# A change to a kernel

A Trainium2 kernel in Tile. Each change is traced through the code before it is run; then its result is given, and at the end why.

## The inputs

From the reference program:

~~~python
D_MODEL = 1024
BATCH = 1
SEQ = 512
DEPTH = 1
HEAD_DIM = 64
D_MIX = D_MODEL
GDN_HEADS = (D_MIX // 2) // HEAD_DIM
GDN_WIDTH = GDN_HEADS * HEAD_DIM
SWA_Q_HEADS = (D_MIX - GDN_WIDTH) // HEAD_DIM
SWA_KV_HEADS = 2
SWA_GROUP = SWA_Q_HEADS // SWA_KV_HEADS
SWA_WIDTH = SWA_Q_HEADS * HEAD_DIM
SWA_KV_WIDTH = SWA_KV_HEADS * HEAD_DIM
WINDOW = 128
CONV_WIDTH = 4
CHUNK = 64
D_FF = ((8 * D_MODEL // 3 + 255) // 256) * 256
PROJ_WIDTH = 4 * GDN_WIDTH + 2 * GDN_HEADS + SWA_WIDTH + 2 * SWA_KV_WIDTH
EPS = 1e-6
N_META = 16
N_BRANCH = 4
POOL_WINDOWS = (2, 4, 8, 16)
POOL_GROUP = 64
POOL_W = POOL_GROUP * 4
MLA_HEADS = 8
QK_NOPE = 64
QK_ROPE = 32
V_DIM = 64
Q_RANK = 256
KV_RANK = 128
ROPE_THETA = 10000.0
MLA_W = MLA_HEADS * V_DIM
Q_BLOCK = 128
CONF_W = 256
CONF_K = 31
SC_W = 256
SC_K = 3
IN_W = sum(IN_SPLITS)
_drawn_inputs = setup_inputs
def setup_inputs(seed=0):
    out = dict(first_inputs(seed))
    for name, value in second_inputs(seed + 1).items():
        if name != "x":
            out[name + "_2"] = value
    return out
def setup_inputs(seed=0):
    import zlib
    import numpy as np
    out = dict(_drawn_inputs(seed))
    spreads = {}
    factors = {'q_norm_w': 3.929,
     'k_norm_w': 4.373,
     'gate_bias_2': 8.0,
     'pool_scale_2': 19.297,
     'q_norm_g_2': 8.0,
     'kv_norm_g_2': 8.0,
     'conf_dw_b_2': 6.435,
     'conf_ln_g_2': 23.499,
     'conf_ln_b_2': 50.204,
     'sinks': 4.001}
    for name, (base, spread) in spreads.items():
        noise = np.random.default_rng([zlib.crc32(name.encode()), seed]).standard_normal(out[name].shape)
        drawn = base * np.exp(spread * noise) if base else spread * noise
        out[name] = __import__('jax').numpy.asarray(drawn.astype(out[name].dtype))
    for name, factor in factors.items():
        out[name] = (out[name] * factor).astype(out[name].dtype)
    return out
~~~

## The kernel

This version passes the check below. Parts that the changes do not touch are left out, as marked.

~~~python
from contextlib import ExitStack
import numpy as np
import concourse.bass as bass
import concourse.tile as tile
from concourse import mybir
F32 = mybir.dt.float32
F32R = mybir.dt.float32r
I32 = mybir.dt.int32
AF = mybir.ActivationFunctionType
ALU = mybir.AluOpType
AX = mybir.AxisListType
PSUM = bass.MemoryType.PSUM
P = 128
T = 512
D = 1024
KD = 8
NB = 4
NOSYNC = mybir.DependencyInfo(mybir.DependencyClass.NoSync, mybir.DependencyReason.DATA)
# ... lines 19 to 26 stand in the diff
OUT_AT = ("qkT", "Kt", "Z", "kT", "Vt", "Z")
FFN_W_AT = (0, 1, 5, 7)
STAT_AT = (2, 4)
HEADS_AT = (1, 2, 3, 5, 8, 11, 13, 15)
# ... lines 31 to 34 left out
Z2 = ("ckv", "cq", "ga", "a", "pv", "sc", "sx", "bg", "pg", "cg", "sg", "mg", "gl")
# ... lines 36 to 47 left out
for _n, _w in (("ident", 128), ("negq", 128), ("tri", 128), ("negm", 128), ("lev", 128), ("dist", 256),
# ... lines 49 to 73 left out
def _rope():
    inv = (1.0 / (10000.0 ** (np.arange(0, 32, 2, dtype=np.float32) / np.float32(32)))).astype(np.float32)
# ... lines 76 to 86 left out
def _pack(inp):
    f = {k: np.asarray(v) for k, v in inp.items()}
    def tiles(w, cols=None):
# ... lines 90 to 104 left out
    order = []
# ... lines 106 to 122 left out
    cs = lambda o, n: [r(o + P * i, o + P * i + P) for i in range(n)]
# ... lines 124 to 151 left out
    def put(n, m):
        v[:, VEC[n]:VEC[n] + m.shape[1]] = m
    put("c", cols(f["c"][0]))
    put("b_ada", cols(f["b_ada"][0]))
    put("norm1", cols(f["norm1_w"][0]))
    put("norm2", cols(f["norm2_w"][0]))
    put("pre", cols(f["pre_norm_g_2"][0]))
    cw = f["conv_w"][0][:, 0, :].reshape(4, 12, P)
    put("conv", cw.transpose(2, 1, 0).reshape(P, 48))
    two = lambda u: np.concatenate([u, u])[:, None]
    put("gdnw", two(f["gdn_norm_w"][0]))
    put("qw", two(f["q_norm_w"][0]))
    put("kw", two(f["k_norm_w"][0]))
    put("gbias", cols(f["gate_bias_2"][0]))
    put("pscale", cols(f["pool_scale_2"][0]))
    put("qg", cols(f["q_norm_g_2"][0]))
    put("kvg", cols(f["kv_norm_g_2"][0]))
    put("cdw", f["conf_dw_w_2"][0].reshape(31, 2, P).transpose(2, 1, 0).reshape(P, 62))
    put("cdb", cols(f["conf_dw_b_2"][0]))
    put("lng", cols(f["conf_ln_g_2"][0]))
    put("lnb", cols(f["conf_ln_b_2"][0]))
    put("scw", f["sc_dw_w_2"][0].reshape(3, 2, P).transpose(2, 1, 0).reshape(P, 6))
# ... lines 174 to 177 left out
class Halves:
    def __init__(self, a, b):
        self.t = (a, b)
    def __getitem__(self, idx):
        k = idx[1]
# ... lines 183 to 189 stand in the diff
    const = pool("const")
    res = pool("res")
    wp = pool("wp")
    hm = pool("hm")
    st = pool("st")
    ps = pool("ps", space=PSUM)
    banks = {"mm": (0, 1, 2, 3), "g": (4, 5), "sm": (6, 7), "inv": (0, 1, 2), "rec": (4,), "so": (5,),
             "swa": (3, 7), "po": (6,), "out": (0, 1, 2)}
    turns = {}
    def psum(stream="mm"):
        i = turns[stream] = turns.get(stream, -1) + 1
        t = banks[stream][i % len(banks[stream])]
        return ps.tile([P, 512], F32, tag=f"b{t}", name=f"ps_{stream}")
# ... lines 203 to 205 left out
    def xtile(k):
        return res.tile([P, T], F32, name=f"x{k}", tag=f"x{k}")
    xT = [xtile(k) for k in range(KD)]
    S.dma_start(out=vec, in_=A["vec"])
    for k in range(KD):
        nc.sync.dma_start(out=xT[k], in_=A["xT"][k])
# ... lines 212 to 216 left out
    G.memset(ones, 1.0)
    def vc(name, i=0):
        return vec[:, VEC[name] + i:VEC[name] + i + 1]
    def cc(name, w, o=0):
        if CST[name] < NCB:
            return cst[:, CST[name] + o:CST[name] + o + w]
        return csta[:, CST[name] - NCB + o:CST[name] - NCB + o + w]
    ident = cc("ident", P)
    def load_w(ap, split=True, n=8, eng=V, into=None):
        raw = wp.tile([P, 8, P], F32, tag="raw", name="raw", bufs=3)
# ... lines 227 to 230 left out
        S.activation(out=hi[:, 0:n, :], in_=raw[:, 0:n, :], func=AF.Copy)
        eng.tensor_tensor(out=lo[:, 0:n, :], in0=raw[:, 0:n, :], in1=hi[:, 0:n, :].bitcast(F32), op=ALU.subtract)
        return hi, lo
    def split(src, hi, lo, scale=None, eng=V):
        S.activation(out=hi, in_=src, func=AF.Copy, scale=1.0 if scale is None else scale)
# ... lines 236 to 240 left out
        S.activation(out=t, in_=t, func=AF.Copy, scale=s)
    def mm3(dst, w, wk, x, first=True, last=True):
# ... lines 243 to 249 left out
    S.activation(out=ct, in_=c0, func=AF.Tanh, scale=0.5)
    V.scalar_tensor_tensor(out=cact, in0=ct, scalar=1.0, in1=c0, op0=ALU.add, op1=ALU.mult)
    V.tensor_scalar(out=cact, in0=cact, scalar1=0.5, scalar2=None, op0=ALU.mult)
    mod = const.tile([P, 48], F32, name="mod")
    def gemv(how, acc, views, after=None):
        n = acc.shape[1]
        for k, src in enumerate(views):
            c = cact[:, k:k + 1]
            if how == "V":
                if k == 0:
                    ins = V.tensor_scalar(out=acc, in0=src, scalar1=c, scalar2=None, op0=ALU.mult)
                    if after is not None:
                        tc.add_manual_dep(ins.ins, after.ins.name, NOSYNC, reason="order")
# ... lines 263 to 266 left out
            else:
                S.activation(out=src, in_=src, func=AF.Copy, scale=c)
                G.tensor_tensor(out=acc, in0=acc, in1=src, op=ALU.add)
    early = []
    def early_slots():
        for tag, n in (("qkT", 8), ("Z", 8), ("Kt", 1), ("Vt", 1), ("kT", 4), ("qT", 4)):
            if n == 1:
                t = gp.tile([P, 4, T], F32, tag=tag, name="ada")
                early.extend(t[:, i, :] for i in range(4))
            else:
                early.extend(gp.tile([P, T], F32, tag=tag, name="ada", bufs=n) for _ in range(n))
    def ada1_load(k):
        raws = []
        for i in range(4):
            t = early.pop(0)
            nc.sync.dma_start(out=t, in_=A["ada1"][k, i])
            raws.append(t)
        return raws
    def adaln1(k, how, raws, after=None):
        views = [raws[kk // 2][:, kk % 2 * 2 * P:kk % 2 * 2 * P + 2 * P] for kk in range(KD)]
        pt = psum("sm")
        if how == "E":
# ... lines 289 to 292 left out
        else:
            acc = accp.tile([P, T], F32, tag="acc", name="acc", bufs=2)[:, 0:2 * P]
            gemv(how, acc, views, after)
# ... lines 296 to 302 stand in the diff
            raws = ring()
            w = 2 * T // len(raws)
            for n, raw in enumerate(raws):
                nc.sync.dma_start(out=raw, in_=src[:, n * w:(n + 1) * w])
# ... lines 307 to 312 stand in the diff
        c = 16 + 4 * g
        for j in range(4):
# ... lines 315 to 320 stand in the diff
        p_ = t.shape[0]
        yt = st.tile([P, 32], F32, tag="rsy" + sfx, name="rsy", bufs=2)
        zt = st.tile([P, 32], F32, tag="rsz" + sfx, name="rsz", bufs=2)
        y, z = yt[0:p_, 0:w], zt[0:p_, 0:w]
        V.tensor_scalar(out=y.bitcast(I32), in0=t.bitcast(I32), scalar1=1, scalar2=None, op0=ALU.logical_shift_right)
        V.tensor_scalar(out=y.bitcast(I32), in0=y.bitcast(I32), scalar1=-1.0, scalar2=float(0x5F3759DF),
                        op0=ALU.mult, op1=ALU.add)
# ... lines 328 to 331 left out
    def work(w=T):
        return st.tile([P, TM], F32, tag="work", name="work", bufs=4)[:, 0:w]
    def rms_stat(tiles, n, width=T, scratch=work):
        acc = st.tile([P, T], F32, tag="sqacc", name="sqacc")
        S.activation(out=acc[:, 0:width], in_=tiles[0], func=AF.Square)
# ... lines 337 to 341 left out
        pt = psum("sm")
        for b in range(nb):
            w = min(P, width - b * P)
            ins = E.matmul(pt[0:w, b:b + 1], acc[:, b * P:b * P + w], ones[:, 0:1], start=True, stop=True)
        w = min(P, width)
        rs = st.tile([P, NB], F32, tag="rs", name="rs", bufs=2)
        V.tensor_scalar(out=rs[0:w, 0:nb], in0=pt[0:w, 0:nb], scalar1=1.0 / n, scalar2=EPS, op0=ALU.mult, op1=ALU.add)
        rsqrt(rs[0:w, 0:nb], nb)
        return rs, ins
    def rms_spread(rs, width=T):
        bc = psum("g")
        for b in range(-(-width // P)):
            w = min(P, width - b * P)
            ins = E.matmul(bc[:, b * P:b * P + w], rs[0:w, b:b + 1].to_broadcast([w, P]), ident[0:w, 0:w],
                           start=True, stop=True)
        return bc, ins
    def rms_bc(tiles, n, width=T):
# ... lines 359 to 361 left out
        V.scalar_tensor_tensor(out=a, in0=mod[:, sc:sc + 1], scalar=1.0, in1=w, op0=ALU.add, op1=ALU.mult)
        t1 = work()
        V.tensor_tensor(out=t1, in0=xt, in1=bc, op=ALU.mult)
        S.activation(out=t1, in_=t1, func=AF.Identity, scale=a, bias=mod[:, sh:sh + 1])
        split(t1, hh, hl)
    gp = pool("gp")
    gs = pool("gs")
    sw = pool("sw")
    early_slots()
    raws, fw = [], []
    def first_w(i):
        if i == 0:
            raw = wp.tile([P, 8, P], F32, tag="raw", name="raw", bufs=3)[:, :, 0:64]
            nc.sync.dma_start(out=raw, in_=A["gab"])
            w = sw.tile([P, 8, 64], F32R, tag="sc", name="wgab", bufs=2)
# ... lines 377 to 381 left out
        raw = load_w(A["win"][FIRST[i] - 1], split=False)
# ... lines 383 to 413 left out
        for w, pt in zip(fw[1:], fp[1:]):
            mm3(pt, w, [k], [h[k]], first=k == 0, last=k == KD - 1)
    started = dict(zip(FIRST, fp))
    def spare_w(i):
        raw = load_w(A["win"][i - 1], split=False)
        parts = []
        for n in range(2):
            a_, b_ = [gp.tile([P, T], F32R, tag="qkT", name="wfirst", bufs=8) for _ in range(2)]
# ... lines 422 to 429 left out
        pt = psum()
        mm3(pt, w, range(KD), h)
        return pt
    def g2k(tag, bufs=1, dt=F32):
        return gp.tile([P, T], dt, tag=tag, name=tag, bufs=bufs)
# ... lines 435 to 437 left out
    pt = proj(0)
    gab = xtile(0)
    S.activation(out=gab[0:64, :], in_=pt[0:64, :], func=AF.Copy)
    pt = psum("sm")
# ... lines 442 to 446 left out
    S.activation(out=gsum, in_=ptv[:, :, 0:16], func=AF.Copy)
    V.tensor_tensor(out=gsum, in0=ptv[:, :, 32:48], in1=gsum, op=ALU.add)
    b8 = lambda ap: ap.rearrange("p (b h) -> p b h", b=NB)
    r8 = lambda ap: ap.rearrange("p (o h) -> p o h", o=1).to_broadcast([P, NB, 8])
    xa, mn, ea, z, z2, po, ga, beta = [sp[:, i, :] for i in range(8)]
    V.tensor_tensor(out=b8(xa), in0=gsum[:, :, 0:8], in1=r8(rows[:, 0:8]), op=ALU.add)
    S.activation(out=b8(beta), in_=gsum[:, :, 8:16], func=AF.Tanh, scale=0.5)
    V.tensor_scalar(out=beta, in0=beta, scalar1=0.5, scalar2=0.5, op0=ALU.mult, op1=ALU.add)
    V.tensor_scalar(out=mn, in0=xa, scalar1=-1.0, scalar2=None, op0=ALU.mult)
    V.tensor_tensor(out=mn, in0=mn, in1=xa, op=ALU.min)
    S.activation(out=ea, in_=mn, func=AF.Exp)
    V.tensor_scalar(out=z, in0=ea, scalar1=2.0, scalar2=None, op0=ALU.add)
    V.reciprocal(out=z, in_=z)
    V.tensor_tensor(out=z, in0=z, in1=ea, op=ALU.mult)
    V.tensor_tensor(out=z2, in0=z, in1=z, op=ALU.mult)
    V.tensor_scalar(out=po, in0=z2, scalar1=1.0 / 17, scalar2=None, op0=ALU.mult)
    for d in (15, 13, 11, 9, 7, 5, 3):
        V.scalar_tensor_tensor(out=po, in0=po, scalar=1.0 / d, in1=z2, op0=ALU.add, op1=ALU.mult)
    V.scalar_tensor_tensor(out=po, in0=po, scalar=1.0, in1=z, op0=ALU.add, op1=ALU.mult)
    V.tensor_scalar(out=xa, in0=xa, scalar1=0.0, scalar2=None, op0=ALU.max)
    V.scalar_tensor_tensor(out=po, in0=po, scalar=2.0, in1=xa, op0=ALU.mult, op1=ALU.add)
    al = gs.tile([P, 8], F32, name="al")
    S.activation(out=al, in_=rows[:, 8:16], func=AF.Exp)
    V.scalar_tensor_tensor(out=b8(ga), in0=b8(po), scalar=-1.0, in1=r8(al), op0=ALU.mult, op1=ALU.mult)
    pt = psum("sm")
    E.matmul(pt[:, 0:32], cc("tri", P), ga, start=True, stop=True)
    gcol = gs.tile([P, 32], F32, name="gcol")
    V.tensor_copy(out=gcol, in_=pt[:, 0:32])
    egc = gs.tile([P, 32], F32, name="egc")
    S.activation(out=egc, in_=gcol, func=AF.Exp)
    pt = psum("sm")
    E.matmul(pt[:, 0:32], ones, ga, start=True, stop=True)
    kdx = gs.tile([P, 32], F32, name="kdx")
    V.tensor_tensor(out=kdx, in0=pt[:, 0:32], in1=gcol, op=ALU.subtract)
    S.activation(out=kdx, in_=kdx, func=AF.Exp)
    dec = gs.tile([P, 4, 4], F32, name="dec")
    for e in range(2):
        S.activation(out=dec[64 * e:64 * e + 64, :, :].rearrange("p q b -> p b q"),
                     in_=pt[64 * e:64 * e + 64, 0:32].rearrange("p (b q e) -> p b q e", b=NB, e=2)[:, :, :, e], func=AF.Exp)
    pt = psum("sm")
    E.transpose(pt[0:32, 0:P], gcol, ident)
    grow = gs.tile([32, P], F32, name="grow")
    S.activation(out=grow, in_=pt[0:32, 0:P], func=AF.Copy)
    gdram = tc.dram_tile([32, P], F32, name="gdram")
    S.dma_start(out=gdram, in_=grow)
    Zf, Zi, qkT = {}, {}, {}
    for b in range(NB):
        for e in range(2):
            Zf[b, e] = gp.tile([P, T], F32, tag="Z", name="Z", bufs=8)
            nc.sync.dma_start(out=Zf[b, e].rearrange("p (q t) -> p q t", q=4),
                              in_=gdram.rearrange("(o b q e) t -> o b q e t", o=1, b=NB, e=2)[:, b, :, e, :].to_broadcast([P, 4, P]))
    hconv = const.tile([P, 48], F32, name="hconv")
    V.tensor_scalar(out=hconv, in0=vec[:, VEC["conv"]:VEC["conv"] + 48], scalar1=0.5, scalar2=None, op0=ALU.mult)
    turn = [0]
# ... lines 501 to 513 stand in the diff
        S.activation(out=th, in_=y, func=AF.Tanh)
        ins = V.scalar_tensor_tensor(out=dst, in0=th, scalar=1.0, in1=y, op0=ALU.add, op1=ALU.mult)
        for f in fill[0:FILL]:
            with tc.issue_after(ins.ins):
                f()
        del fill[0:FILL]
    def kstat(pt, dst, scale):
        sq = work()
        S.activation(out=sq, in_=pt, func=AF.Square)
        V.tensor_reduce(out=dst, in_=sq.rearrange("p (g d) -> p g d", d=64), axis=AX.X, op=ALU.add)
        V.tensor_scalar(out=dst, in0=dst, scalar1=scale, scalar2=EPS, op0=ALU.mult, op1=ALU.add)
        rsqrt(dst, 8)
    qT, kT = {}, {}
    rk = gs.tile([P, 3, NB * 8], F32, name="rk")
    Kt = gp.tile([P, 4, T], F32, tag="Kt", name="Kt")
    Vt = gp.tile([P, 4, T], F32, tag="Vt", name="Vt")
    gz = gp.tile([P, 4, T], F32, tag="gz", name="gz")
    rq = gs.tile([P, 3, NB * 8], F32, name="rq")
    x16 = gs.tile([P, T], F32, name="x16")
    tile_of = lambda kind, p: 1 + 6 * (p // 2) + 2 * kind + p % 2
    def head_sums(src, dst, p):
        pt = psum("g")
        tr4(src, pt)
        sq = work()
        S.activation(out=sq, in_=pt, func=AF.Square)
        V.tensor_reduce(out=dst.rearrange("p (b q e) -> p b q e", b=NB, e=2)[:, :, p, :],
# ... lines 540 to 542 left out
        kT[p] = g2k("kT", 4)
# ... lines 544 to 546 left out
        V.tensor_scalar(out=rk[:, 0, :], in0=rk[:, 0, :], scalar1=EPS, scalar2=None, op0=ALU.add)
        V.reciprocal(out=rk[:, 1, :], in_=rk[:, 0, :])
        V.tensor_tensor(out=rk[:, 1, :], in0=rk[:, 1, :], in1=beta, op=ALU.mult)
        V.tensor_copy(out=rk[:, 2, :], in_=rk[:, 0, :])
        rsqrt(rk[:, 2, :], 32)
        V.tensor_tensor(out=rk[:, 2, :], in0=rk[:, 2, :], in1=rk[:, 0, :], op=ALU.mult)
    def key_rows(p):
        pt = psum("g")
        for b in range(NB - 1):
            E.transpose(pt[:, b * P:(b + 1) * P], kT[p][:, b * P:(b + 1) * P], ident)
        w = (NB - 1) * P
        V.tensor_tensor(out=Kt[:, p, 0:w].rearrange("p (b e d) -> p b e d", e=2, d=64),
                        in0=pt[:, 0:w].rearrange("p (b e d) -> p b e d", e=2, d=64),
                        in1=kdx.rearrange("p (b q e o) -> p b q e o", b=NB, e=2, o=1)[:, 0:NB - 1, p, :, :]
                        .to_broadcast([P, NB - 1, 2, 64]), op=ALU.mult)
    def queries(p):
        qT[p] = g2k("qT", 4)
        conv_silu(tile_of(1, p), p, qT[p])
        head_sums(qT[p], rq[:, 0, :], p)
    def values(p):
        vT = xtile(6 + p % 2)
        conv_silu(tile_of(2, p), 8 + p, vT)
        pt = psum("g")
        tr4(vT, pt)
        V.tensor_tensor(out=Vt[:, p, :].rearrange("p (b e d) -> p b e d", e=2, d=64),
                        in0=pt.rearrange("p (b e d) -> p b e d", e=2, d=64),
                        in1=rk[:, 2, :].rearrange("p (b q e o) -> p b q e o", b=NB, e=2, o=1)[:, :, p, :, :]
                        .to_broadcast([P, NB, 2, 64]), op=ALU.mult)
    def a3(t):
        return t.rearrange("p (b t) -> p b t", b=NB)
    def bcm(ap):
# ... lines 578 to 589 stand in the diff
        def part(q):
            hd = b * 8 + 2 * q + e
            V.scalar_tensor_tensor(out=dt[:, q * P:(q + 1) * P], in0=gr[:, q * P:(q + 1) * P],
                                   scalar=gcol[:, hd:hd + 1], in1=cc("negm", P), op0=ALU.subtract, op1=ALU.add)
# ... lines 594 to 597 left out
    per_head = lambda t, n=16: t.rearrange("p (h o) -> p h o", o=1).to_broadcast([P, t.shape[1], n])
    per_row = lambda t, n=32: t.rearrange("p (o r) -> p o r", o=1).to_broadcast([P, n, t.shape[1]])
    def key_products(b, e):
        at = Zf[b, e]
        o, sl_ = 64 * e, slice(b * P, (b + 1) * P)
        kk = []
        def part(q):
            if q == 0:
                kk.append(psum("blk"))
                for i in range(4):
                    E.matmul(kk[0][:, i * P:(i + 1) * P], kT[i][o:o + 64, sl_], kT[i][o:o + 64, sl_], start=True, stop=True)
            c, hd = slice(q * P, (q + 1) * P), b * 8 + 2 * q + e
            V.scalar_tensor_tensor(out=at[:, c], in0=kk[0][:, c], scalar=rk[:, 1, hd:hd + 1], in1=qkT[b, e][:, c],
                                   op0=ALU.mult, op1=ALU.mult)
            if q == 3:
                for g in range(4):
                    w = slice(32 * g, 32 * g + 32)
                    S.activation(out=c32[0][w, b * 8 + e:b * 8 + 8:2, :], in_=a3(at)[w, :, w], func=AF.Copy)
        fill.extend(lambda q=q: part(q) for q in range(4))
    c32 = []
    def block_inverse():
        lo = gs.tile([P, T], F32R, tag="on", name="a16l")
        hi = gs.tile([P, T], F32R, tag="tt", name="a16h")
        av = c32[0][:, :, 0:16]
        V.tensor_scalar(out=av, in0=av, scalar1=cc("m2", 1), scalar2=None, op0=ALU.mult)
        V.scalar_tensor_tensor(out=av, in0=c32[0][:, :, 16:32], scalar=cc("m2", 1, 1), in1=av, op0=ALU.mult, op1=ALU.add)
        split(av, g16(hi), g16(lo))
        sel = [sw.tile([P, T], F32R, tag=t, name="sel", bufs=2 if t == "pT" else 1) for t in ("ksT", "Vs", "pT", "pT")]
        for j in range(4):
            G.tensor_tensor(out=a3(sel[j]), in0=bcm(cc("blk", P)),
                            in1=cc("m16", 16)[:, j:16:4].rearrange("p (j o) -> p j o", o=1).to_broadcast([P, 4, P]), op=ALU.mult)
        x = g16(x16)
        V.tensor_copy(out=x, in_=per_row(cc("m16", 16)))
        for j in range(15):
            n = 15 - j
            ne = n + n % 2
            pt = psum("blk")[:, 0:32 * ne]
            for i, w in enumerate((lo, hi)):
                E.matmul(pt, sel[j % 4][:, j // 4 * P:j // 4 * P + P], g16(w)[:, :, 16 - ne:16], start=i == 0, stop=i == 1)
            tmp = gs.tile([P, T], F32, tag="vn", name="tmp", bufs=2)[:, 0:32 * n].rearrange("p (h r) -> p h r", r=n)
# ... lines 638 to 701 stand in the diff
    hcol = lambda t: t.rearrange("p (h o) -> p h o", o=1).to_broadcast([P, 8, 64])
    h3 = lambda t: t.rearrange("p (h d) -> p h d", h=8)
    blk = lambda t, b, hd: t[b, hd % 2][:, hd // 2 * P:hd // 2 * P + P]
    def recur(b):
        s = slice(b * P, (b + 1) * P)
        St = states[-1]
        tt = gs.tile([P, 4, P], F32, tag="tt", name="tt")
        if b:
# ... lines 710 to 715 stand in the diff
        lo, hi = slice(0, 64), slice(64, P)
        half = lambda t, hd, r, c: t[b, hd % 2][r, hd // 2 * P + c.start:hd // 2 * P + c.stop]
        hs = lambda hd: slice(hd * 64, hd * 64 + 64)
        for hd in range(8):
# ... lines 720 to 733 stand in the diff
                o = 64 * (hd % 2)
                q = hd // 2
                E.matmul(pS[o:o + 64, q * 64:(q + 1) * 64], Kt[:, q, b * P + o:b * P + o + 64], vn[:, hd * 64:(hd + 1) * 64],
                         start=True, stop=True)
            Sn = gs.tile([P, 4, 64], F32, tag="St", name="St", bufs=3)
            psv = pS[:, 0:256].rearrange("p (q d) -> p q d", q=4)
            if b:
                V.tensor_tensor(out=Sn, in0=St, in1=dec[:, :, b:b + 1].to_broadcast([P, 4, 64]), op=ALU.mult)
                V.tensor_tensor(out=Sn, in0=Sn, in1=psv, op=ALU.add)
# ... lines 743 to 754 stand in the diff
        if b:
            V.tensor_tensor(out=on, in0=on, in1=po_, op=ALU.add)
        else:
            S.activation(out=on, in_=po_, func=AF.Copy)
        sq = work()
        S.activation(out=sq, in_=on, func=AF.Square)
        f0 = gs.tile([P, 8], F32, tag="fs", name="fs", bufs=2)
        V.tensor_reduce(out=f0, in_=h3(sq), axis=AX.X, op=ALU.add)
        V.tensor_tensor(out=f0, in0=f0, in1=rq[:, 1, b * 8:b * 8 + 8], op=ALU.mult)
        V.tensor_scalar(out=f0, in0=f0, scalar1=EPS, scalar2=None, op0=ALU.add)
# ... lines 765 to 774 stand in the diff
        S.activation(out=th, in_=pt, func=AF.Tanh, scale=0.5)
        V.scalar_tensor_tensor(out=gz[:, p, :], in0=th, scalar=1.0, in1=pt, op0=ALU.add, op1=ALU.mult)
        G.tensor_scalar(out=gz[:, p, :], in0=gz[:, p, :], scalar1=hgw, scalar2=None, op0=ALU.mult)
    hgw = const.tile([P, 1], F32, name="hgw")
    V.tensor_scalar(out=hgw, in0=vc("gdnw"), scalar1=0.5, scalar2=None, op0=ALU.mult)
    qkw = const.tile([P, 1], F32, name="qkw")
    V.tensor_tensor(out=qkw, in0=vc("qw"), in1=vc("kw"), op=ALU.mult)
    ring2 = lambda: [sw.tile([P, 4, 256], F32, tag="sc", name="ada", bufs=2).rearrange("p a b -> p (a b)")]
    banks.update({"mm": (0, 1, 2), "blk": (3, 7), "sm": (6,)})
    keys(0)
    queries(0)
    adaln2(0, "A", ring2)
    for p in range(1, 4):
# ... lines 788 to 792 left out
        if p == ADA_AT[0]:
            adaln2(1, "A", ring2)
    key_scales()
    c32.append(sw.tile([P, 32, 32], F32, tag="sc", name="c32", bufs=2))
# ... lines 797 to 800 left out
    for n, f in enumerate(rest):
# ... lines 802 to 807 left out
        if n in ADA_AT[1]:
            adaln2(2 + ADA_AT[1].index(n), "A", ring2)
    for p in range(4):
        key_rows(p)
    V.tensor_scalar(out=rq[:, 0, :], in0=rq[:, 0, :], scalar1=EPS, scalar2=None, op0=ALU.add)
    rsqrt(rq[:, 0, :], 32)
    V.scalar_tensor_tensor(out=rq[:, 1, :], in0=rq[:, 0, :], scalar=1.0 / 4096, in1=rq[:, 0, :], op0=ALU.mult, op1=ALU.mult)
    V.tensor_scalar(out=rq[:, 2, :], in0=rq[:, 0, :], scalar1=0.125, scalar2=None, op0=ALU.mult)
    pt = proj(17)
    kraw = xtile(6)
    S.activation(out=kraw, in_=pt, func=AF.Copy)
    pt = psum("g")
    tr4(kraw, pt)
    rks = gs.tile([P, 8], F32, name="rks")
    kstat(pt, rks, 1.0 / 64)
    V.tensor_tensor(out=kraw.rearrange("p (g d) -> p g d", d=64), in0=pt.rearrange("p (g d) -> p g d", d=64),
                    in1=rks.rearrange("p (g o) -> p g o", o=1).to_broadcast([P, 8, 64]), op=ALU.mult)
    pt = psum("g")
    tr4(kraw, pt)
    ksT = sw.tile([P, T], F32, name="ksT")
    V.tensor_scalar(out=ksT, in0=pt, scalar1=qkw, scalar2=None, op0=ALU.mult)
    pt = proj(18)
    vraw = xtile(7)
    S.activation(out=vraw, in_=pt, func=AF.Copy)
    pt = psum("g")
    tr4(vraw, pt)
    Vs = sw.tile([P, T], F32, name="Vs")
# ... lines 835 to 841 stand in the diff
        qsT.append(t)
        pt = psum("g")
        tr4(t, pt)
# ... lines 845 to 852 stand in the diff
        sc = sw.tile([P, 4, 256], F32, tag="sc", name="sc", bufs=2)
        for jj in range(2):
            pp = psum("swa")
            for j in (2 * jj, 2 * jj + 1):
                f = (j % 2) * 256
                k0 = (b - 1) * P if b else 0
                E.matmul(pp[:, f + c0_:f + 256], qsT[j][o:o + 64, b * P:(b + 1) * P], ksT[o:o + 64, k0:(b + 1) * P],
                         start=True, stop=True)
            for j in (2 * jj, 2 * jj + 1):
                f = (j % 2) * 256
                V.scalar_tensor_tensor(out=sc[:, j, c0_:256], in0=pp[:, f + c0_:f + 256],
                                       scalar=rqs[:, j, b, kv:kv + 1], in1=cc("dist", 256 - c0_, c0_),
                                       op0=ALU.mult, op1=ALU.add)
        sm = gs.tile([P, 4, 4], F32, tag="smx", name="smx", bufs=2)
        mx, es, dn, nm = [sm[:, i, :] for i in range(4)]
        V.tensor_reduce(out=mx, in_=sc[:, :, c0_:256], axis=AX.X, op=ALU.max)
        V.tensor_tensor(out=mx, in0=mx, in1=cc("slope", 4, 4 * kv), op=ALU.mult)
        V.tensor_tensor(out=mx, in0=mx, in1=rows[:, 16 + 4 * kv:20 + 4 * kv], op=ALU.max)
        V.tensor_scalar(out=nm, in0=mx, scalar1=-1.0, scalar2=None, op0=ALU.mult)
        V.tensor_tensor(out=es, in0=rows[:, 16 + 4 * kv:20 + 4 * kv], in1=mx, op=ALU.subtract)
        S.activation(out=es, in_=es, func=AF.Exp)
        for j in range(4):
            S.activation(out=sc[:, j, c0_:256], in_=sc[:, j, c0_:256], func=AF.Exp, scale=2.0 ** -(4 * kv + j + 1),
                         bias=nm[:, j:j + 1], accum_out=dn[:, j:j + 1])
        V.tensor_tensor(out=dn, in0=dn, in1=es, op=ALU.add)
        V.reciprocal(out=dn, in_=dn)
        for j in range(4):
# ... lines 880 to 925 stand in the diff
    def mixed_split(c):
        for k in (4, 5, 6, 7, 0, 1, 2, 3):
            split((qsT[k - 4] if k >= 4 else gz[:, k, :])[:, c], mixed[k][0][:, c], mixed[k][1][:, c])
    def old_slots(tag):
        if tag in ("Kt", "Vt", "gz"):
            t = gp.tile([P, 4, T], F32R, tag=tag, name="kept")
            return [t[:, i, :] for i in range(4)]
        if tag == "sc":
            ts = [sw.tile([P, 4, 256], F32R, tag=tag, name="kept", bufs=2).rearrange("p a b -> p (a b)") for _ in range(2)]
            return [t[:, i * T:(i + 1) * T] for t in ts for i in range(2)]
        return [gp.tile([P, T], F32R, tag=tag, name="kept", bufs=4 if tag in ("kT", "qT") else 8) for _ in range(4)]
    def kept_w(ap, tag):
        raw = load_w(ap, split=False)
        t = old_slots(tag)
        for n in range(2):
            split(raw[:, 4 * n:4 * n + 4, :].rearrange("p a b -> p (a b)"), t[2 * n], t[2 * n + 1])
        return Halves(t[0], t[2]), Halves(t[1], t[3])
    wout = {}
    def out_proj(c, also=()):
        for n, m in enumerate((4, 5, 6, 7, 0, 1, 2, 3)):
            if m not in wout:
                wout[m] = load_w(A["wout"][m]) if n < 2 else kept_w(A["wout"][m], OUT_AT[n - 2])
# ... lines 948 to 961 left out
    V.scalar_tensor_tensor(out=a2, in0=mod[:, 32:40], scalar=1.0, in1=vec[:, VEC["norm2"]:VEC["norm2"] + KD],
                           op0=ALU.add, op1=ALU.mult)
# ... lines 964 to 972 left out
        return rms_stat([x[:, c] for x in xT], D, 256, lambda: sw.tile([P, T], F32, tag="pT", name="sq", bufs=2))
# ... lines 974 to 988 left out
    rs, ins = half_stat(HALF[1])
    with tc.issue_after(ins.ins):
        first_half(2, HALF[0])
    bc, ins = rms_spread(rs, 256)
# ... lines 993 to 1002 left out
    for j in range(NF):
# ... lines 1004 to 1013 left out
        S.activation(out=th, in_=pg, func=AF.Tanh, scale=0.5)
        fa = ff.tile([P, T], F32, tag="fa", name="fa", bufs=2)
        V.scalar_tensor_tensor(out=fa, in0=th, scalar=1.0, in1=pg, op0=ALU.add, op1=ALU.mult)
        V.tensor_tensor(out=fa, in0=fa, in1=pu, op=ALU.mult)
        ah = ff.tile([P, T], F32R, tag=f"ah{j}", name=f"ah{j}")
        al_ = ff.tile([P, T], F32R, tag=f"al{j}", name=f"al{j}")
        split(fa, ah, al_, scale=0.5)
# ... lines 1021 to 1024 left out
        if j in (8, 12):
            adaln2(6 + (j == 12), "V", lambda: [ff.tile([P, T], F32, tag=late.pop(), name="ada") for _ in range(2)])
    for m in range(KD):
        pt = psum()
# ... lines 1029 to 1032 left out
        V.scalar_tensor_tensor(out=xT[m], in0=pt, scalar=mod[:, 40 + m:41 + m], in1=xT[m], op0=ALU.mult, op1=ALU.add)
# ... lines 1034 to 1084 left out
    def znorm(name, i, dst, full=False):
        for pt, c in zproj(name, i, full):
            d = dst[:, c] if full else dst
            ins = V.tensor_tensor(out=d, in0=pt, in1=rstd[:, c], op=ALU.mult)
# ... lines 1089 to 1092 left out
    def zsilu(name, i, dst=None):
# ... lines 1094 to 1097 left out
        dst = z if dst is None else dst
# ... lines 1099 to 1133 left out
    raw = load_w(A["win2"][0], split=False)
# ... lines 1135 to 1146 left out
    NK = 2
# ... lines 1148 to 1154 left out
    raw = load_w(A["wukv"], split=False).rearrange("p a b -> p (a b)")
# ... lines 1156 to 1243 left out
    def short_conv(i):
# ... lines 1245 to 1250 left out
        wj = lambda j: vc("scw", 3 * i + j)
# ... lines 1252 to 1293 left out
    def mla_head(hd):
        if hd % 4 == 0:
            raw = load_w(A["wuq"][hd // 4], split=False)
# ... lines 1297 to 1308 left out
        kb = hd % NK
# ... lines 1310 to 1344 left out
        po_ = psum("o")
        for b in range(NB + 1):
            nk = NM if b == 0 else P
            i0 = max(b - 1, 0)
# ... lines 1349 to 1432 left out
    for k in range(KD):
        raw = wp.tile([P, 8, P], F32, tag="raw", name="raw", bufs=3)
# ... lines 1435 to 1443 left out
    for b in range(NB):
# ... lines 1445 to 1447 left out
        for n in range(2):
# ... lines 1449 to 1454 left out
            pp = sa.tile([P, T], F32, tag=("ph", "pl")[n], name="pp", bufs=2)
            pts.append(pp)
            for c in (slice(0, T),) if n == 0 or b < NB - 1 else (slice(0, 256), slice(256, T)):
                po_ = psum()[:, 0:c.stop - c.start]
# ... lines 1459 to 1496 left out
~~~

## The check

Each version is built for the chip and then run in the instruction-level simulator with its race detector on. The run must end, and the outputs must be finite and agree with the reference within bounds. A version can fail by a data race, a semaphore race, a deadlock, NaN or inf, wrong values, a read of memory that it has not written, or a refusal by the build. The simulator fills memory that was never written with NaN and refuses most reads of bytes that still belong to an earlier tile. Tile gives a tile its slot at its first write; tiles of one tag take their slots in the order in which the code first writes them, while other ready work may be reordered; a deadlock over slots is found when the kernel is built.

## Change 1, to the kernel above

~~~diff
--- before.py
+++ after.py
@@ -19,8 +19,13 @@
 FIRST = (0, 1, 2, 7)
 SPARE = (3, 8)
 ADA_ON = "VAEVAVEV"
-ADA_AT = (2, (3, 4), (3, 6))
-TURNS = (0, 0, 1, 1, 0, 2, 1, 2, 3, 2, 3, 3)
+ADA_AT = (2, (3, 4))
+DENSE = ("Q0", "i0", "Q1", "i0", "Q2", "i0", "Q3", "i0", "z0", "i0", "z1", "d0", "z2", "z3")
+CHAIN = ("r0", "i1", "s", "a4", "r0", "i1", "s", "r0", "i1", "s", "r0", "i1", "s", "s", "r1", "i1",
+         "s", "r1", "d1", "s", "s", "r1", "o0", "i2", "s", "r1", "i2", "s", "s", "r1", "i2", "s",
+         "r2", "i2", "s", "a4", "i2", "s", "a5", "o0", "r2", "d2", "s", "r2", "o1", "s", "i3", "r2",
+         "i3", "s", "r2", "i3", "s", "r3", "i3", "s", "a5", "i3", "s", "o1", "r3", "d3", "s", "r3",
+         "o2", "s", "r3", "s", "o2", "s", "o3", "o3")
 FILL = 8
 TAPS = 2
 INV_AT = 3
@@ -183,7 +188,19 @@
         return self.t[k // 4][:, k % 4 * P:k % 4 * P + P]
 def build(ctx, tc, A, out):
     nc = tc.nc
-    V, S, G, E = nc.vector, nc.scalar, nc.gpsimd, nc.tensor
+    V, S, G = nc.vector, nc.scalar, nc.gpsimd
+    class Ordered:
+        strict, last = False, None
+        def put(self, ins):
+            if self.strict and self.last is not None:
+                tc.add_manual_dep(ins.ins, self.last.ins.name, NOSYNC, reason="order")
+            self.last = ins
+            return ins
+        def matmul(self, *a, **k):
+            return self.put(nc.tensor.matmul(*a, **k))
+        def transpose(self, *a, **k):
+            return self.put(nc.tensor.transpose(*a, **k))
+    E = Ordered()
     scope = [ctx]
     def pool(name, bufs=1, **kw):
         return scope[0].enter_context(tc.tile_pool(name=name, bufs=bufs, **kw))
@@ -296,7 +313,7 @@
             for j in range(2):
                 E.matmul(pt[:, j:j + 1], acc[:, j * P:(j + 1) * P], ones[:, 0:1], start=True, stop=True)
         V.tensor_tensor(out=mod[:, k:k + 9:8], in0=pt[:, 0:2], in1=vec[:, VEC["b_ada"] + k:VEC["b_ada"] + k + 9:8], op=ALU.add)
-    def adaln2(g, how, ring):
+    def adaln2_steps(g, how, ring):
         views = []
         for i in range(4):
             src = A["ada2"][g, i].rearrange("p a b -> p (a b)")
@@ -307,6 +324,7 @@
                 views += [raw[:, j:j + T] for j in range(0, w, T)]
         acc = accp.tile([P, T], F32, tag="acc", name="acc", bufs=2)
         gemv(how, acc, views)
+        yield
         pt = psum("sm")
         for j in range(4):
             E.transpose(pt[:, j * P:(j + 1) * P], acc[:, j * P:(j + 1) * P], ident)
@@ -315,6 +333,10 @@
             S.activation(out=acc[:, j * P:(j + 1) * P], in_=pt[:, j * P:(j + 1) * P], func=AF.Copy,
                          accum_out=mod[:, c + j:c + j + 1])
         V.tensor_tensor(out=mod[:, c:c + 4], in0=mod[:, c:c + 4], in1=vec[:, VEC["b_ada"] + c:VEC["b_ada"] + c + 4], op=ALU.add)
+        yield
+    def adaln2(g, how, ring):
+        for _ in adaln2_steps(g, how, ring):
+            pass
     accp = pool("accp", 2)
     last_rs = [None]
     def rsqrt(t, w, sfx=""):
@@ -501,13 +523,11 @@
     fill = []
     def conv_silu(i, ct_, dst):
         pt = proj(i)
-        raw = xtile(turn[0] % 2)
-        S.activation(out=raw, in_=pt, func=AF.Copy)
         y = xtile(2 + turn[0] % 2)
         wj = lambda j: hconv[:, ct_ * 4 + j:ct_ * 4 + j + 1]
         S.activation(out=y, in_=pt, func=AF.Copy, scale=wj(3))
         for j in (1, 2, 3):
-            V.scalar_tensor_tensor(out=y[:, j:T], in0=raw[:, 0:T - j], scalar=wj(3 - j), in1=y[:, j:T],
+            V.scalar_tensor_tensor(out=y[:, j:T], in0=pt[:, 0:T - j], scalar=wj(3 - j), in1=y[:, j:T],
                                    op0=ALU.mult, op1=ALU.add)
         th = xtile(4 + turn[0] % 2)
         turn[0] += 1
@@ -578,12 +598,6 @@
         return ap.rearrange("p (o t) -> p o t", o=1).to_broadcast([P, NB, P])
     def htile(tag):
         return hm.tile([P, TM], F32, tag=tag, name=tag)[:, 0:T]
-    rot = {"n": 0}
-    def tmp_tile(b):
-        if b == 0:
-            return work()
-        rot["n"] += 1
-        return htile(f"l{4 + rot['n'] % 4}")
     def decay(b, e):
         dt = qkT[b, e] = g2k("qkT", 8)
         gr = Zf[b, e]
@@ -638,64 +652,77 @@
             V.tensor_tensor(out=tmp, in0=pt.rearrange("p (h r) -> p h r", r=ne)[:, :, ne - n:ne],
                             in1=x[:, :, j:j + 1].to_broadcast([P, 32, n]), op=ALU.mult)
             V.tensor_tensor(out=x[:, :, j + 1:16], in0=x[:, :, j + 1:16], in1=tmp, op=ALU.subtract)
+    stream_of = lambda b: "sm" if b == 0 else "inv"
+    def decayed(b):
+        s = slice(b * P, (b + 1) * P)
+        qk = [psum(stream_of(b)) for _ in range(2)]
+        for q in range(4):
+            for e in range(2):
+                o = 64 * e
+                E.matmul(qk[e][:, q * P:(q + 1) * P], kT[q][o:o + 64, s], qT[q][o:o + 64, s], start=True, stop=True)
+        for e in range(2):
+            V.tensor_tensor(out=qkT[b, e], in0=qk[e], in1=qkT[b, e], op=ALU.mult)
     def inverse(b):
-        at, x = {}, {}
-        s = slice(b * P, (b + 1) * P)
-        cs = [slice(q * P, (q + 1) * P) for q in range(4)]
+        at = {}
+        stream = stream_of(b)
+        ends = (slice(0, 64), slice(64, P))
+        def products(dst, left, right):
+            for q in range(4):
+                for r in ends:
+                    c = slice(q * P + r.start, q * P + r.stop)
+                    E.matmul(dst[r, c], left[r, c], right[r, c], start=True, stop=True)
+        zs = ([xtile(6 + e) for e in range(2)] if b == 0 else [htile(f"h{2 + e}") for e in range(2)] if b == 1 else
+              [htile(f"h{e}") for e in range(2)] if b == 2 else [gp.tile([P, T], F32, tag="Z", name="Z", bufs=8) for _ in range(2)])
+        x = ([gs.tile([P, T], F32, tag="vn", name="x", bufs=2) for _ in range(2)] if b == 0 else
+             [htile(("h6", "h7", "l0", "l1", "l2", "l3")[2 * b - 2 + e]) for e in range(2)])
         for e in range(2):
-            i = 2 * (b % 2) + e
-            o = 64 * e
-            dt = qkT[b, e]
             at[e] = Zf[b, e]
-            z = Zi[b, e] = (xtile(6 + e) if b == 0 else htile(f"h{i}") if b == 1 else
-                            htile(f"h{e}") if b == 2 else gp.tile([P, T], F32, tag="Z", name="Z", bufs=8))
+            z = Zi[b, e] = zs[e]
             xb = x16.rearrange("p (b q e o r) -> p b q e o r", b=NB, e=2, o=1, r=16)[:, b, :, e, :, :].to_broadcast([P, 4, 8, 16])
             G.tensor_tensor(out=z.rearrange("p (q k r) -> p q k r", q=4, r=16), in0=xb,
                             in1=cc("blk", P).rearrange("p (a k r) -> p a k r", a=1, r=16).to_broadcast([P, 4, 8, 16]), op=ALU.mult)
-            x[e] = (gs.tile([P, T], F32, tag="vn", name="x", bufs=2) if b == 0 else
-                    htile(f"h{4 + i}" if b < 2 else f"l{i}"))
             V.transpose(out=x[e], in_=z)
-            qk = psum("g" if b == 0 else "inv")
-            for q in range(4):
-                E.matmul(qk[:, cs[q]], kT[q][o:o + 64, s], qT[q][o:o + 64, s], start=True, stop=True)
-            V.tensor_tensor(out=dt, in0=qk, in1=dt, op=ALU.mult)
         yield
+        pp, pj = [psum(stream) for _ in range(2)], []
+        for e in range(2):
+            products(pp[e], at[e], x[e])
+            pj.append(work())
+            for r in ends:
+                V.tensor_tensor(out=a3(pj[e])[r, :, r], in0=a3(pp[e])[r, :, r],
+                                in1=bcm(cc("lev", P))[r, :, r], op=ALU.mult)
+        yield
+        pz = [psum(stream) for _ in range(2)]
         for e in range(2):
             z = Zi[b, e]
-            pp = psum("g" if b == 0 else "inv")
-            for c in cs:
-                E.matmul(pp[:, c], at[e][:, c], x[e][:, c], start=True, stop=True)
-            pj = tmp_tile(b)
-            V.tensor_tensor(out=a3(pj), in0=a3(pp), in1=bcm(cc("lev", P)), op=ALU.mult)
-            pz = psum("g" if b == 0 else "inv")
-            for c in cs:
-                E.matmul(pz[:, c], pj[:, c], z[:, c], start=True, stop=True)
-            V.tensor_tensor(out=z, in0=z, in1=pz, op=ALU.subtract)
+            products(pz[e], pj[e], z)
+            for r in ends:
+                V.tensor_tensor(out=a3(z)[r, :, r], in0=a3(z)[r, :, r], in1=a3(pz[e])[r, :, r], op=ALU.subtract)
             V.transpose(out=x[e], in_=z)
         yield
+        pp = [psum(stream) for _ in range(2)]
+        for e in range(2):
+            products(pp[e], at[e], x[e])
+            for o in (0, 64):
+                S.activation(out=a3(blank[e])[o + 32:o + 64, :, o:o + 32], in_=a3(pp[e])[o + 32:o + 64, :, o:o + 32], func=AF.Copy)
+        yield
+        pz = [psum(stream) for _ in range(2)]
         for e in range(2):
             z = a3(Zi[b, e])
-            pp = psum("g" if b == 0 else "inv")
-            for c in cs:
-                E.matmul(pp[:, c], at[e][:, c], x[e][:, c], start=True, stop=True)
-            pj = blank[e]
+            products(pz[e], blank[e], Zi[b, e])
             for o in (0, 64):
-                S.activation(out=a3(pj)[o + 32:o + 64, :, o:o + 32], in_=a3(pp)[o + 32:o + 64, :, o:o + 32], func=AF.Copy)
-            pz = psum("g" if b == 0 else "inv")
-            for c in cs:
-                E.matmul(pz[:, c], pj[:, c], Zi[b, e][:, c], start=True, stop=True)
-            for o in (0, 64):
-                S.activation(out=z[o:o + 32, :, o + 32:o + 64], in_=a3(pz)[o:o + 32, :, o + 32:o + 64], func=AF.Copy, scale=-1.0)
+                S.activation(out=z[o:o + 32, :, o + 32:o + 64], in_=a3(pz[e])[o:o + 32, :, o + 32:o + 64], func=AF.Copy, scale=-1.0)
+        yield
     def state_product(dst, xT_, St, b, stream):
+        pk = [psum(stream) for _ in range(2)]
         d4 = dst.rearrange("p (q e d) -> p q e d", q=4, e=2)
         g4 = egc[:, b * 8:b * 8 + 8].rearrange("p (q e) -> p q e", q=4)
+        for q in range(4):
+            for e in range(2):
+                o = 64 * e
+                E.matmul(pk[e][:, q * 64:(q + 1) * 64], xT_[q][o:o + 64, b * P:(b + 1) * P], St[o:o + 64, q, :],
+                         start=True, stop=True)
         for e in range(2):
-            o = 64 * e
-            pk = psum(stream)
-            for q in range(4):
-                E.matmul(pk[:, q * 64:(q + 1) * 64], xT_[q][o:o + 64, b * P:(b + 1) * P], St[o:o + 64, q, :],
-                         start=True, stop=True)
-            V.tensor_tensor(out=d4[:, :, e, :], in0=pk[:, 0:256].rearrange("p (q d) -> p q d", q=4),
+            V.tensor_tensor(out=d4[:, :, e, :], in0=pk[e][:, 0:256].rearrange("p (q d) -> p q d", q=4),
                             in1=g4[:, :, e:e + 1].to_broadcast([P, 4, 64]), op=ALU.mult)
     states = [None]
     vns = [None] * NB
@@ -710,6 +737,7 @@
             state_product(tt.rearrange("p q w -> p (q w)"), kT, St, b, "rec")
             V.tensor_tensor(out=tt, in0=Vt[:, :, s], in1=tt, op=ALU.subtract)
             src = tt
+            yield
         else:
             src = Vt[:, :, s]
         px = psum("rec")
@@ -720,14 +748,17 @@
             E.matmul(px[lo, hs(hd)], half(Zi, hd, lo, lo), src[lo, hd // 2, hs(hd % 2)], start=True, stop=True)
         x1 = work()[lo, :]
         S.activation(out=x1, in_=px[lo, :], func=AF.Copy)
-        pa = psum("inv")
+        yield
+        pa = psum("rec")
         for hd in range(8):
             E.matmul(pa[hi, hs(hd)], half(Zf, hd, lo, hi), x1[:, hs(hd)], start=True, stop=True)
         V.tensor_tensor(out=tt[hi], in0=src[hi], in1=pa[hi, :].rearrange("p (q w) -> p q w", q=4), op=ALU.subtract)
+        yield
         for hd in range(8):
             E.matmul(px[hi, hs(hd)], half(Zi, hd, hi, hi), tt[hi, hd // 2, hs(hd % 2)], start=True, stop=True)
         vn = vns[b] = gs.tile([P, T], F32, tag="vn", name="vn", bufs=2)
         V.tensor_tensor(out=h3(vn), in0=h3(px), in1=hcol(rk[:, 1, b * 8:b * 8 + 8]), op=ALU.mult)
+        yield
         if b < NB - 1:
             pS = psum("rec")
             for hd in range(8):
@@ -743,12 +774,13 @@
             else:
                 V.tensor_copy(out=Sn, in_=psv)
             states.append(Sn)
+            yield
     def outputs(b):
         s = slice(b * P, (b + 1) * P)
         St, vn = states[b], vns[b]
         on = gs.tile([P, T], F32, tag="on", name="on")
         if b:
-            state_product(on, qT, St, b, "so")
+            state_product(on, qT, St, b, "inv")
         po_ = psum("so")
         for hd in range(8):
             E.matmul(po_[:, hd * 64:(hd + 1) * 64], blk(qkT, b, hd), vn[:, hd * 64:(hd + 1) * 64], start=True, stop=True)
@@ -765,10 +797,12 @@
         rsqrt(f0, 8, "s")
         V.tensor_tensor(out=f0, in0=f0, in1=rq[:, 2, b * 8:b * 8 + 8], op=ALU.mult)
         V.tensor_tensor(out=h3(on), in0=h3(on), in1=hcol(f0), op=ALU.mult)
+        yield
         pt = psum("so")
         for q in range(4):
             E.transpose(pt[:, q * P:(q + 1) * P], on[:, q * P:(q + 1) * P], ident)
         V.tensor_tensor(out=gz[:, :, s], in0=pt.rearrange("p (q t) -> p q t", q=4), in1=gz[:, :, s], op=ALU.mult)
+        yield
     def gate_z(p):
         pt = proj(13 + p)
         th = xtile(4 + p % 2)
@@ -835,7 +869,7 @@
     S.activation(out=Vs, in_=pt, func=AF.Copy)
     qsT = []
     rqs = sw.tile([P, 4, NB, 2], F32, name="rqs")
-    for j in range(4):
+    def swa_query(j):
         pt = proj(19 + j)
         t = xtile(j)
         S.activation(out=t, in_=pt, func=AF.Copy)
@@ -845,8 +879,6 @@
         kstat(pt, rqs[:, j, :, :].rearrange("p b e -> p (b e)"), 1.0 / 64)
         isl = cc("islope", 5, j)[:, 0:5:4].rearrange("p (o e) -> p o e", o=1).to_broadcast([P, NB, 2])
         V.tensor_tensor(out=rqs[:, j, :, :], in0=rqs[:, j, :, :], in1=isl, op=ALU.mult)
-    for p in range(4):
-        gate_z(p)
     def swa_scores(b, kv):
         o = 64 * kv
         c0_ = 0 if b else P
@@ -880,46 +912,63 @@
             scale_by(sc[:, j, c0_:256], dn[:, j:j + 1])
         return sc
     swa_po = [None]
-    def swa_values(b, kv, sc):
-        o = 64 * kv
-        if kv == 0:
-            swa_po[0] = psum("po")
-        po_ = swa_po[0]
-        kbs = (0, 1) if b else (1,)
-        for kb in kbs:
-            pp = psum("swa")
-            for j in range(4):
-                E.transpose(pp[:, j * P:(j + 1) * P], sc[:, j, kb * P:(kb + 1) * P], ident)
-            pT = sw.tile([P, T], F32, tag="pT", name="pT", bufs=2)
-            S.activation(out=pT, in_=pp, func=AF.Copy)
-            kblk = b - 1 + kb
-            E.matmul(po_[o:o + 64, :], Vs[:, kblk * P + o:kblk * P + o + 64], pT, start=kb == kbs[0], stop=kb == 1)
-        if kv == 1:
-            for j in range(4):
-                S.activation(out=qsT[j][:, b * P:(b + 1) * P], in_=po_[:, j * P:(j + 1) * P], func=AF.Copy)
-    swa_units = [(b, kv) for b in range(NB) for kv in range(2)]
-    swa_sc = []
-    def swa_step(n):
-        if n < len(swa_units):
-            swa_sc.append(swa_scores(*swa_units[n]))
-        if n:
-            swa_values(*swa_units[n - 1], swa_sc[n - 1])
+    def swa_steps():
+        units = [(b, kv) for b in range(NB) for kv in range(2)]
+        ready = [swa_scores(*units[0])]
+        yield
+        for n, (b, kv) in enumerate(units):
+            if n + 1 < len(units):
+                ready.append(swa_scores(*units[n + 1]))
+                yield
+            o, sc, pT = 64 * kv, ready[n], []
+            kbs = (0, 1) if b else (1,)
+            for kb in kbs:
+                pp = psum("swa")
+                for j in range(4):
+                    E.transpose(pp[:, j * P:(j + 1) * P], sc[:, j, kb * P:(kb + 1) * P], ident)
+                pT.append(sw.tile([P, T], F32, tag="pT", name="pT", bufs=2))
+                S.activation(out=pT[-1], in_=pp, func=AF.Copy)
+            yield
+            if kv == 0:
+                swa_po[0] = psum("po")
+            po_ = swa_po[0]
+            for kb, t in zip(kbs, pT):
+                kblk = b - 1 + kb
+                E.matmul(po_[o:o + 64, :], Vs[:, kblk * P + o:kblk * P + o + 64], t, start=kb == kbs[0], stop=kb == 1)
+            if kv == 1:
+                for j in range(4):
+                    S.activation(out=qsT[j][:, b * P:(b + 1) * P], in_=po_[:, j * P:(j + 1) * P], func=AF.Copy)
+            yield
     blank = [accp.tile([P, T], F32, tag="acct", name="blank", bufs=2) for _ in range(2)]
     for t in blank:
         G.memset(t, 0.0)
     steps = [inverse(b) for b in range(NB)]
     ring_x = lambda: [xtile(4), xtile(5)]
-    for n, b in enumerate(TURNS):
-        if n <= len(swa_units):
-            swa_step(n)
-        if n in ADA_AT[2]:
-            adaln2(2 + len(ADA_AT[1]) + ADA_AT[2].index(n), "A", ring_x)
-        with tc.high_priority(offset=1000):
-            done = next(steps[b], "done") == "done"
-        if done:
-            for f in (recur, outputs):
-                with tc.high_priority(offset=1000):
-                    f(b)
+    running = {("s", 0): swa_steps()}
+    for g in (4, 5):
+        running["a", g] = adaln2_steps(g, "A", ring_x)
+    for b in range(NB):
+        running["i", b], running["r", b], running["o", b] = steps[b], recur(b), outputs(b)
+    def step(name):
+        kind, i = name[0], int(name[1:] or 0)
+        if kind == "Q":
+            swa_query(i)
+        elif kind == "z":
+            gate_z(i)
+        else:
+            with tc.high_priority(offset={"r": 2000, "s": 0, "a": 0}.get(kind, 1000)):
+                if kind == "d":
+                    decayed(i)
+                else:
+                    next(running[kind, i], None)
+    banks["sm"] = (6, 7)
+    for name in DENSE:
+        step(name)
+    banks.update({"inv": (0, 1), "rec": (4, 5), "so": (2,), "sm": (6,)})
+    E.strict, E.last = True, None
+    for name in CHAIN:
+        step(name)
+    E.strict = False
     mixed = [(hm.tile([P, TM], F32R, tag=f"h{p}", name="mh")[:, 0:T], hm.tile([P, TM], F32R, tag=f"l{p}", name="ml")[:, 0:T])
              for p in range(8)]
     HALF = (slice(0, 256), slice(256, T))
~~~

### Trace

1. Hunks in order.
- Constants: `ADA_AT` loses its third entry; `TURNS` gives way to `DENSE` and `CHAIN`.
- `E` becomes `Ordered`, which chains TensorE instructions with NOSYNC edges when `strict`.
- `adaln2_steps` yields after `gemv` and at the end; tag `acc` (2 slots), stream `sm`.
- `conv_silu` reads `pt` (PSUM) in place of `raw`.
- `tmp_tile` is removed; `pj` always comes from `work()` (4 slots).
- `decayed` is split off; `inverse` uses 64×64 `products` on rows 0:64 and 64:128 of one PSUM tile; block 0 moves from `g` to `sm`.
- `state_product` takes both `pk` first and interleaves `e`.
- `recur` and `outputs` yield; `pa` moves to `rec`; the `outputs` state product moves to `inv`.
- `swa_query`, `swa_steps`, `step`; banks become `inv` (0,1), `rec` (4,5), `so` (2,), `sm` (6,7) then (6,).

2. Do all generators finish? `inverse` has 5 yields. `DENSE` holds five `i0`; `CHAIN` holds five each of `i1`, `i2`, `i3`. `recur(0)` has 4 yields and four `r0`; `recur(1)` and `recur(2)` have 5 and get five each; `recur(3)` has 4 and gets "r3" (tt), "r3" (x1), "r3" (pa), then a fourth "r3" before the second `o2`. The count is four, so `vns[3]` is set before `o3`. `swa_steps` has 1 + 7·3 + 2 = 24 yields, and `CHAIN` holds 24 `s`. Each `o` and `a` appears twice. All code is emitted.

3. Producer before consumer. `states[1]` is appended at the fourth `r0`, before the first `r1`. `Zi[b]` is used at the second `r{b}`, which follows the fifth `i{b}` for b = 1, 2, 3; `DENSE` finishes `i0`. Each `d{b}` precedes `o{b}`. `outputs(b)` reads `states[b]`, which exists by then. `gz` is gated in `DENSE` before any `o`.

4. `conv_silu`: `in0=pt[:, 0:T - j]` is the only PSUM tensor input, and `in1=y` is SBUF. VectorE may read it. The ScalarE read of `pt` writes `y`, which the VectorE chain reads, so the two are ordered.

5. Are unwritten bytes read in `inverse`? `pp`, `pz` and `pj` are written and read only on `[r, :, r]`. `blank` is memset and then gets its off-diagonal 32-blocks. `z` is written whole by GpSimd, and `x` whole by `V.transpose`. `recur` reads `Zi` only at (lo,lo) and (hi,hi), which the half products still compute. The block-0 `x` takes both `vn` slots and is last read at the fourth `i0`, before any `vn`.

6. Slots in SBUF. `zs` for b = 1 uses h2, h3 as before; `x` uses h6, h7, l0..l3; the `h` tiles are last read by the projections in `DENSE`, and the `i1` writes wait for those. For b = 3, two more `Z` tiles need `Zf[0]` released, last read at the second `r0`. `vn`: vns[2] (fourth `r2`) needs vns[0], read in the first `o0`, far earlier; vns[3] needs vns[1], read in the first `o1`. `St` has 3 slots for 3 states. `on`: the first `o1` follows the second `o0`. `acc` for `a5` takes the other slot from `a4`. `xtile(4)`, `xtile(5)` for `a5` wait only on the `gemv` of `a4`. `work`: `pj` lives from the second to the third `i`, `x1` from the second to the third `r`; between them at most `sq` and `x1` are added, so 4 slots suffice.

7. Slots in PSUM. `rec` alternates banks 4, 5. In `recur(b)`, `pk` takes both, `px` one, `pa` the other, and `pS` reuses the bank of `px` after `vn` has read it. `inv` tiles are written and evacuated within one step. Bank 6 is shared by `po` and `sm`. The `s` numbers that write `po` for kv 0 and kv 1 are 4/7, 10/13, 16/19 and 22/24. The second `a4` falls between `s` 13 and 14; the second `a5` falls between `s` 19 and 20. Bank 6 is free both times, so the strict chain closes no cycle. In `DENSE`, banks 6, 7 serve `i0` and `d0` within single steps.

8. Row tiles across banks. `decayed` and `state_product` alternate `e` = 0 (rows 0:64) and `e` = 1 (rows 64:128), but into `qk[e]` and `pk[e]`, two live tiles in two banks. That pair is clean.

9. Row tiles in one bank. `products` issues, for q = 0, `E.matmul(dst[r, c], left[r, c], right[r, c], ...)` with r = 0:64, c = 0:64, then r = 64:128, c = 64:128; q = 3 ends with c = 384:448 and 448:512. All eight go to one `dst`, so to one bank. The operands start at partition 0 and then 64, so neighbours on TensorE come from different row tiles. Are they ordered? The Trainium skill, "TensorE: Matmul & The Clock Gate", says matmuls of distinct row groups run concurrently, about 4 ns apart; start and end order does not keep them apart. No semaphore lies between two TensorE instructions here, and the `Ordered` edge is NOSYNC and inactive in `DENSE`.

10. Does the partition split save it? The first write covers quadrants 0 and 1, the second quadrants 2 and 3. The Trainium skill, "PSUM — Partial Sum Buffer", gives a measured collision for row tiles in one bank and quadrant, and clean runs for different engines in different quadrants. It also quotes the vendor that different row tiles cannot use the same bank at once, with no quadrant exception. Its hardware-team statement allows different quadrants for two engines. These writes are also different column tiles on disjoint partitions, which the vendor text allows within one bank. Collisions are tracked per bank and quadrant, and these pairs share no quadrant. The suspicion weakens but is not fully closed. Values are safe: each matmul has `start=True, stop=True`, and its bit clear touches only its own quadrants.

11. `recur` writes `px[lo]` from rows 0:64 and later `px[hi]` from rows 64:128; the second waits on `tt[hi]`, which descends from `x1`, a read of the first. In `swa_steps`, the two `po_` groups lie in different quadrants and each opens with `start`. `swa_scores` reads `qsT[j]` block b for kv 1 before the copy that overwrites that block.

12. The bodies that use `ADA_AT[1]` are partly left out; the printed lines use only `ADA_AT[0]` and `ADA_AT[1]`. Groups 4 and 5 are now emitted through `running`. SBUF does not grow.

13. Weighing. Counts, slots and first writes close. The riskiest new access is the pair of row-tile matmuls in `products` sharing a bank; `dst[r, c]` with `ends = (slice(0, 64), slice(64, P))` keeps them in disjoint quadrants, which should close it. A bank conflict there is the second forecast. The version is expected to pass.

Verdict before the run: it passes the check (chance of passing: 62 in 100).

### Result

The version passed the check. It also gave the right result on a Trainium2 chip.

## Why change 1 passed

A near version failed with a data race:

~~~text
PsumBankConflict: PSUM bank conflict (core 0): PE WRITE(ps_rec_2397) and the earlier PE WRITE(ps_rec_2397) both use PSUM bank 7, partitions 0-31, and nothing orders them: the earlier instruction is PE instruction #942 and engine PE is only synchronized with PE instructions through #917. PSUM collision: two Tensor Engine matmuls from different row tiles (stationary operands at SBUF partitions 0 and 64, tiling mode 64x128) write the same PSUM bank quadrant (partitions 0-127 and 0-127) without ordering. The PE array runs different row tiles of one tiling mode concurrently; on trn2 this is NRT error 1004 (PSUM_COLLISION) at 4 or more fp32 columns per matmul and silently wrong sums at 1-2 columns [cut]
~~~

From that version to this one:

~~~diff
--- before.py
+++ after.py
@@ -714,11 +714,15 @@
         yield
     def state_product(dst, xT_, St, b, stream):
-        pk = psum(stream).rearrange("p (e q d) -> p q e d", e=2, q=4)
-        g4 = egc[:, b * 8:b * 8 + 8].rearrange("p (q e o) -> p q e o", q=4, o=1)
+        pk = [psum(stream) for _ in range(2)]
+        d4 = dst.rearrange("p (q e d) -> p q e d", q=4, e=2)
+        g4 = egc[:, b * 8:b * 8 + 8].rearrange("p (q e) -> p q e", q=4)
+        for q in range(4):
+            for e in range(2):
+                o = 64 * e
+                E.matmul(pk[e][:, q * 64:(q + 1) * 64], xT_[q][o:o + 64, b * P:(b + 1) * P], St[o:o + 64, q, :],
+                         start=True, stop=True)
         for e in range(2):
-            o = 64 * e
-            for q in range(4):
-                E.matmul(pk[:, q, e, :], xT_[q][o:o + 64, b * P:(b + 1) * P], St[o:o + 64, q, :], start=True, stop=True)
-        V.tensor_tensor(out=dst.rearrange("p (q e d) -> p q e d", q=4, e=2), in0=pk, in1=g4.to_broadcast([P, 4, 2, 64]), op=ALU.mult)
+            V.tensor_tensor(out=d4[:, :, e, :], in0=pk[e][:, 0:256].rearrange("p (q d) -> p q d", q=4),
+                            in1=g4[:, :, e:e + 1].to_broadcast([P, 4, 64]), op=ALU.mult)
     states = [None]
     vns = [None] * NB
@@ -777,5 +781,5 @@
         on = gs.tile([P, T], F32, tag="on", name="on")
         if b:
-            state_product(on, qT, St, b, "so")
+            state_product(on, qT, St, b, "inv")
         po_ = psum("so")
         for hd in range(8):
~~~

The easiest place to break is `state_product`. Its matmuls take `xT_[q][o:o + 64, ...]` with `o = 64 * e`, so the stationary operands start at partition 0 or 64. These are two row tiles, and each writes all 128 PSUM partitions.

The Trainium skill, "PSUM — Partial Sum Buffer", states the rule: TensorE writes from different row tiles of one tiling mode into one bank and quadrant, with nothing to order them, collide. The message states the same rule.

The near version held both halves in one tile, `pk = psum(stream).rearrange("p (e q d) -> p q e d", e=2, q=4)`. Its message names two PE writes to `ps_rec_2397`, operands at partitions 0 and 64, partitions 0-127 on both sides. That is the `"rec"` call in `recur`, 64 columns per matmul: the tile is named `ps_{stream}`, and the other `rec` matmuls, into `px`, `pa` and `pS`, write only 64 partitions each. Disjoint columns do not help. The message names bank 7, while `rec` here is (4, 5), and the printed lines do not show how the `b{t}` tags map to physical banks.

This version keeps the halves apart with `pk = [psum(stream) for _ in range(2)]`: two live tiles, two banks. That needs a two-bank stream, hence `state_product(on, qT, St, b, "inv")`, as `so` is `(2,)`. Before the change each `e` also took its own `psum(stream)`.

`products` puts two row tiles in one bank, but `dst[r, c]` keeps them in different quadrants. The chip run gave the right result.

The trace in hindsight. The forecast was right. Step 8 decided it: "two live tiles in two banks". It left unstated that `outputs` needed the two-bank `inv` for this. The checker pass and the chip run settle the doubt of steps 9 and 10 about `products`.

Step 6 is false for block 0 in "`x1` from the second to the third `r`": `recur(0)` skips the `yield` under `if b:`, so `x1` is written at the first `r0` and last read at the second; the slots still suffice.

Steps 6 (last reads of the `h` tiles) and 12 (`ADA_AT`, SBUF size) rested on left-out lines.

To carry over. When a change puts 64-row matmuls from partitions 0 and 64 into PSUM, check that each pair of one tiling mode that nothing orders lands in different banks or different quadrants; disjoint columns are not enough. Where two tiles are taken live from one stream, check that the stream lists two banks.
